# A change to a kernel

A Trainium2 kernel in Tile for eight cores. Each change is traced through the code before it is run; then its result is given, and at the end why.

## The inputs

From the reference program:

~~~python
D_MODEL = 1024
BATCH = 1
SEQ = 512
DEPTH = 2
D_FF = 2816
EPS = 1e-6
FOURIER_GROUPS = 8
FOURIER_GROUP_DIM = 128
FOURIER_WIDTH = FOURIER_GROUPS * FOURIER_GROUP_DIM
DIL_PAIRS = ((128, 1), (512, 4), (2048, 16))
DIL_HEADS_PER_GROUP = 2
DIL_HEAD_DIM = 64
DIL_HEADS = DIL_HEADS_PER_GROUP * len(DIL_PAIRS)
DIL_WIDTH = DIL_HEADS * DIL_HEAD_DIM
DIL_OUT_WIDTH = DIL_HEADS_PER_GROUP * DIL_HEAD_DIM
DIFF_HEADS = 4
DIFF_HEAD_DIM = 64
DIFF_QK_WIDTH = DIFF_HEADS * 2 * DIFF_HEAD_DIM
DIFF_V_DIM = 2 * DIFF_HEAD_DIM
DIFF_V_WIDTH = DIFF_HEADS * DIFF_V_DIM
SUBLN_EPS = 1e-5
Q_BLOCK = 128
IN_WIDTH = FOURIER_WIDTH + 3 * DIL_WIDTH + 2 * DIFF_QK_WIDTH + DIFF_V_WIDTH
N_BRANCHES = 3
NUM_BUCKETS = 32
MAX_DISTANCE = 1024
N_BIAS_HEADS = DIL_HEADS + DIFF_HEADS
NEG_INF = -1e30
kernel_name = "hybrid_gated_fourier_dilated_diff_encoder"
_drawn_inputs = setup_float32
def setup_float32(seed: int = 0) -> dict:
    key = jax.random.key(0)
    ks = jax.random.split(key, 26)
    def nrm(k, shape, fan_in):
        return jax.random.normal(k, shape, jnp.float32) * (fan_in ** -0.5)
    def gain(k, shape):
        return 1.0 + 0.05 * jax.random.normal(k, shape, jnp.float32)
    L = DEPTH
    return {
        "x": jax.random.normal(ks[0], (BATCH, SEQ, D_MODEL), jnp.float32),
        "g_ffn1": gain(ks[1], (L, D_MODEL)),
        "w_ffn1_gate": nrm(ks[2], (L, D_MODEL, D_FF), D_MODEL),
        "w_ffn1_up": nrm(ks[3], (L, D_MODEL, D_FF), D_MODEL),
        "w_ffn1_down": nrm(ks[4], (L, D_FF, D_MODEL), D_FF),
        "g_mix": gain(ks[5], (L, D_MODEL)),
        "w_in": nrm(ks[6], (L, D_MODEL, IN_WIDTH), D_MODEL),
        "w_gate": nrm(ks[7], (L, D_MODEL, N_BRANCHES * D_MODEL), D_MODEL),
        "b_gate": 0.02 * jax.random.normal(ks[8], (L, N_BRANCHES * D_MODEL), jnp.float32),
        "w_br_a": nrm(ks[9], (L, FOURIER_WIDTH, D_MODEL), FOURIER_WIDTH),
        "w_br_b": nrm(ks[10], (L, DIL_OUT_WIDTH, D_MODEL), DIL_OUT_WIDTH),
        "w_br_c": nrm(ks[11], (L, DIFF_V_WIDTH, D_MODEL), DIFF_V_WIDTH),
        "w_out": nrm(ks[12], (L, D_MODEL, D_MODEL), D_MODEL),
        "lam_q1": 0.1 * jax.random.normal(ks[13], (L, DIFF_HEAD_DIM), jnp.float32),
        "lam_k1": 0.1 * jax.random.normal(ks[14], (L, DIFF_HEAD_DIM), jnp.float32),
        "lam_q2": 0.1 * jax.random.normal(ks[15], (L, DIFF_HEAD_DIM), jnp.float32),
        "lam_k2": 0.1 * jax.random.normal(ks[16], (L, DIFF_HEAD_DIM), jnp.float32),
        "subln_g": gain(ks[17], (L, DIFF_V_DIM)),
        "rel_bias": 0.5 * jax.random.normal(ks[18], (NUM_BUCKETS, N_BIAS_HEADS), jnp.float32),
        "g_ffn2": gain(ks[19], (L, D_MODEL)),
        "w_ffn2_gate": nrm(ks[20], (L, D_MODEL, D_FF), D_MODEL),
        "w_ffn2_up": nrm(ks[21], (L, D_MODEL, D_FF), D_MODEL),
        "w_ffn2_down": nrm(ks[22], (L, D_FF, D_MODEL), D_FF),
        "g_final": gain(ks[23], (D_MODEL,)),
    }
def setup_float32(seed=0):
    import zlib
    import numpy as np
    out = dict(_drawn_inputs(seed))
    spreads = {}
    factors = {'b_gate': 8.0, 'lam_q1': 3.32, 'lam_k1': 2.879, 'lam_q2': 3.246, 'lam_k2': 3.84}
    for name, (base, spread) in spreads.items():
        noise = np.random.default_rng([zlib.crc32(name.encode()), seed]).standard_normal(out[name].shape)
        drawn = base * np.exp(spread * noise) if base else spread * noise
        out[name] = __import__('jax').numpy.asarray(drawn.astype(out[name].dtype))
    for name, factor in factors.items():
        out[name] = (out[name] * factor).astype(out[name].dtype)
    return out
def setup_inputs():
    return {k: jnp.asarray(v).astype(jnp.bfloat16) for k, v in setup_float32(0).items()}
~~~

## The kernel

This version passes the check below. Parts that the changes do not touch are left out, as marked.

~~~python
import math
import numpy as np
import ml_dtypes
import concourse.bass as bass
from concourse import mybir
BF = mybir.dt.bfloat16
F32 = mybir.dt.float32
I32 = mybir.dt.int32
ACT = mybir.ActivationFunctionType
ALU = mybir.AluOpType
AX = mybir.AxisListType
GROUPS = [list(range(8))]
ALLC = ("core_a", "core_b", "hbm")
S, D, DFF, L = 512, 1024, 2816, 2
FL = DFF // 8
NH = 2
TW = 32
NEG = -1e30
LEAD = 2.0
WARM = {(1, 1, 0): 12, (4, 1, 0): 12, (5, 1, 0): 4, (5, 1, 16): 6}
SPLIT = {"1": (1, 1), "2": (1, 1), "4": (1, 1), "5": (0, 1), "last": (1, 1)}
WARM0 = 20
FFN_PRIO = {"silu": (9,), "ffn": (7, 9, 5, 0), "back": (8, 6, 7), "yp": (3,), "order": (4, 3, 0, 0), "start": (5, 3, 8, 6, 2)}
SUM_ON_DVE = {"0": (0, 0), "2": (1, 1), "3": (0, 0)}
ORDERS = [
    ((0, 0), (0, 1), (1, 0), (2, 0), (1, 1), (2, 1)),
    ((0, 0), (1, 0), (0, 1), (2, 0), (1, 1), (2, 1)),
    ((0, 0), (0, 1), (1, 0), (1, 1), (2, 0), (2, 1)),
    ((0, 0), (1, 0), (2, 0), (0, 1), (1, 1), (2, 1)),
]
PRIO = [
    {
        "spread": (0, 2), "kq": (8, 0), "diff": (2, 0), "kv0": (7, 6), "four_in": (2, 1),
# ... lines 34 to 43 left out
def input_shard_spec():
    return {
        "w_ffn1_gate": (None, None, ALLC),
        "w_ffn1_up": (None, None, ALLC),
        "w_ffn1_down": (None, ALLC, None),
        "w_ffn2_gate": (None, None, ALLC),
        "w_ffn2_up": (None, None, ALLC),
        "w_ffn2_down": (None, ALLC, None),
        "w_out": (None, ALLC, None),
    }
class Sched:
    LAT = {"PE": 0.2, "ACT": 0.2, "DVE": 0.14, "POOL": 0.0, "DMA": 0.7, "LD": 2.0, "ST": 1.0}
    def __init__(self):
        self.free = {e: 0.0 for e in self.LAT}
        self.tasks, self.ev, self.n = [], {}, 0
        self.slots = {"g": [0.0] * 8}
        self.cur = None
        self.t = 0.0
    def spawn(self, gen, prio, at=0.0):
        t = {"k": (prio, self.n), "gen": gen, "ready": at, "pend": at, "op": None, "ev": None, "same": None}
        self.n += 1
        self.tasks.append(t)
        self.advance(t)
    def rel(self, pool):
        t = self.cur
        self.slots[pool].append(max(t["ready"], t["pend"]))
    def advance(self, t):
        while True:
            self.cur = t
            try:
                r = next(t["gen"])
            except StopIteration:
                self.tasks.remove(t)
                return
            if r[0] == "ev":
                if r[1] not in self.ev:
                    t["ev"], t["op"] = r[1], None
                    return
                t["ready"] = max(t["ready"], self.ev[r[1]])
            elif r[0] == "set":
                t["ready"] = max(t["ready"], t["pend"])
                self.ev[r[1]] = t["ready"]
                t["same"] = None
                for o in list(self.tasks):
                    if o["ev"] == r[1]:
                        o["ev"] = None
                        o["ready"] = max(o["ready"], self.ev[r[1]])
                        self.advance(o)
                self.cur = t
            elif r[0] == "spawn":
                self.spawn(r[1], r[2], max(t["ready"], t["pend"]))
                self.cur = t
            elif r[0] == "join":
                t["ready"] = max(t["ready"], t["pend"])
            else:
                t["op"] = r
                return
    def start(self, t):
        e = t["op"][0]
        ready = t["ready"]
        if e == "PE" and t["same"] == "PE":
            ready -= self.LAT["PE"]
        s = max(ready, self.free["DMA" if e == "LD" else e])
        for f in t["op"][2:]:
            if f in self.slots:
                if not self.slots[f]:
                    return None
                s = max(s, min(self.slots[f]))
        return s
    def run(self):
        while self.tasks:
            best, key = None, None
            for t in self.tasks:
                if t["op"] is None:
                    continue
                s = self.start(t)
                if s is not None and (key is None or (round(s, 2), t["k"]) < key):
                    best, key = t, (round(s, 2), t["k"])
            t, s = best, self.start(best)
# ... lines 123 to 126 left out
            self.t = s
            self.free["DMA" if e == "LD" else e] = s + dur
            done = s + dur + self.LAT[e]
            t["pend"] = max(t["pend"], done)
            if "nw" in flags:
                t["same"] = None
                t["ready"] = max(t["ready"], s)
            else:
                t["ready"], t["same"] = done, e
            t["op"] = None
            self.advance(t)
def PE(cols, *flags):
    return ("PE", cols / 1950.0, *flags)
def A(n, *flags):
    return ("ACT", 0.06 + n * 0.00084, *flags)
def V(n, *flags):
    return ("DVE", 0.07 + n * 0.00103, *flags)
def EV(*name):
    return ("ev", name)
def SET(*name):
    return ("set", name)
def _bucket(rel):
    rel = np.asarray(rel)
    half, max_exact = 16, 8
    ret = np.where(rel > 0, half, 0)
    n = np.abs(rel)
    nf = np.maximum(n, 1).astype(np.float32)
    large = max_exact + (
        np.log(nf / np.float32(max_exact)) / np.float32(math.log(1024 / max_exact)) * np.float32(half - max_exact)
    ).astype(np.int32)
    large = np.minimum(large, half - 1)
    return ret + np.where(n < max_exact, n, large)
def _consts():
    b16 = ml_dtypes.bfloat16
# ... lines 161 to 164 left out
    g = np.arange(128)
    ang = 2 * np.pi * ((g[:, None] * g[None, :]) % 128) / 128
    cg = np.concatenate([np.cos(ang), np.sin(ang)], 1) / 16
    s = np.arange(512)
    ang = 2 * np.pi * ((s[:, None] * s[None, :257]) % 512) / 512
    cs = np.stack([np.cos(ang), -np.sin(ang)], 0) / 16
    cs[1, :, 256] = 0.0
    cs = cs.reshape(2, 4, 128, 257).transpose(2, 0, 1, 3).reshape(128, 2056)
    def seg(dist, valid, n):
        oh = np.zeros((33, n), np.float32)
        bk = _bucket(dist)
        for j in range(len(dist)):
            if valid[j]:
                oh[bk[j], j] = 1.0
            else:
                oh[32, j] = NEG
        return oh
    d = np.arange(1024) - 511
    oh_d = seg(d, np.ones(1024, bool), 1024)
# ... lines 184 to 188 left out
    oh = np.concatenate([oh_d, oh_0, oh_1, oh_2], 1)
    return eye.astype(b16), cg.astype(b16), cs.astype(b16), oh.astype(b16)
def kernel(tc, ins, outs):
    nc = tc.nc
    x_in, out = ins["x"], outs[0]
    eye_np, cg_np, cs_np, oh_np = _consts()
    eye_d = nc.inline_tensor(eye_np, name="c_eye")
# ... lines 196 to 198 left out
    sp = nc.sync
    pid = sp.partition_id()
    vpid = nc.vector.partition_id()
    tpar = nc.tensor.partition_id() % 2
    from contextlib import ExitStack
    sc = Sched()
    issued = []
    sends = []
    def exchange(dst, src, stream, **pattern):
        with tc.collective(replica_groups=GROUPS, shared_outs=[dst], sems=1, stream=stream) as c:
            inc = c.remote_dma_broadcast_einops(dst, src, remote_sem=c.sems[0], **pattern)
            if sends:
                tc.add_manual_dep(
                    c.last_trigger.ins, sends[-1].ins.name,
                    mybir.DependencyInfo(mybir.DependencyClass.NoSync, mybir.DependencyReason.DATA),
                    reason="order of sends",
                )
            sends.append(c.last_trigger)
            c.wait_inc(c.sems[0], inc, acquire=[dst])
    def mm(out, lhsT, rhs, start, stop):
        issued.append((sc.t, nc.tensor.matmul(out, lhsT=lhsT, rhs=rhs, start=start, stop=stop)))
    def tr(out, in_, idn):
        issued.append((sc.t, nc.tensor.transpose(out, in_, idn)))
    with ExitStack() as es:
# ... lines 223 to 226 left out
        dp = es.enter_context(tc.tile_pool(name="dram", bufs=1, space=bass.MemoryType.DRAM))
        ps = es.enter_context(tc.psum_pool(name="ps", bufs=8))
        def ct(name, shape, dt=BF):
            return cp.tile(shape, dt, name=name)
        def gps(shape=(128, 512), dt=F32):
            return ps.tile(list(shape), dt, name="g")
        dps = tps = gps
        xt = ap.tile([128, 4, 1024], BF, name="xt", tag="ux")
        for b in range(2):
# ... lines 236 to 238 left out
        sp.dma_start(out=eye[:], in_=eye_d[:])
        ident, rev, ones = eye[:, 0:128], eye[:, 128:256], eye[:, 256:384]
        grow = ct("grow", [48, 128])
        gfirst = ct("gfirst", [16, 128])
        nc.scalar.dma_start(out=gfirst[:], in_=ins["g_ffn1"].rearrange("l (c p) -> (l c) p", p=128))
        gpid = nc.gpsimd.partition_id()
        nc.gpsimd.dma_start(out=grow[0:16, :], in_=ins["g_mix"].rearrange("l (c p) -> (l c) p", p=128))
        nc.gpsimd.dma_start(out=grow[16:32, :], in_=ins["g_ffn2"].rearrange("l (c p) -> (l c) p", p=128))
        nc.gpsimd.dma_start(out=grow[32:40, :], in_=ins["g_final"].rearrange("(c p) -> c p", p=128))
        nc.gpsimd.dma_start(out=grow[40:42, :], in_=ins["subln_g"][:, :])
        nc.gpsimd.dma_start(
            out=grow[42:48, :],
            in_=ins["b_gate"].rearrange("l (b n) -> (l b) n", b=3)[:, bass.ds(gpid * 128, 128)],
        )
        xrow = ct("xrow", [64, 1024])
        OH0, OH1, OH2, OHE = 896, 1920, 2176, 2432
        oh = ct("oh", [33, OHE])
        rb = ct("rb", [33, 4])
        lamr = ct("lamr", [1, 4, 128])
        cg = ct("cg", [128, 256])
        cs = ct("cs", [128, 2, 4, 257])
        nc.vector.memset(rb[:], 1.0)
        idle = ct("idle", [128, 256])
        nc.vector.memset(idle[:], 0.0)
        epsc = {}
        for eps in (1e-6, 1e-5):
            epsc[eps] = ct(f"eps{len(epsc)}", [128, 1], F32)
            nc.vector.memset(epsc[eps][:], eps)
        W = {}
        chain, paced = [], [False]
        def wdma(out, in_):
            d = sp.dma_start(out=out, in_=in_)
            chain.append(d)
            if not paced[0]:
                if len(chain) > 8:
                    tc.add_manual_dep(
                        d.ins, chain[-4].ins.name,
                        mybir.DependencyInfo(mybir.DependencyClass.Sync, mybir.DependencyReason.DATA),
                        reason="load pacing",
                    )
                return
            while len(issued) > 1 and issued[1][0] < sc.t - LEAD:
                issued.pop(0)
            if issued and issued[0][0] < sc.t - LEAD:
                tc.add_manual_dep(
                    d.ins, issued[0][1].ins.name,
                    mybir.DependencyInfo(mybir.DependencyClass.Sync, mybir.DependencyReason.DATA),
                    reason="load pacing",
                )
        def piece(nbytes, run, out, in_):
            yield ("LD", nbytes / (360e3 if run >= 512 else 180e3), "nw")
            wdma(out, in_)
        def load_ffn(l, i):
            wg = wp.tile([128, 8, FL], BF, name="wg", bufs=2)
            wu = wp.tile([128, 8, FL], BF, name="wu", bufs=2)
            wd = wp.tile([128, 3, 1024], BF, name="wd", bufs=2)
            W["ffn", l, i] = (wg, wu, wd)
            n = 2 if (l, i) != (0, 1) else 4
            for c in range(0, 8, n):
                for t, nm in ((wg, "gate"), (wu, "up")):
                    src = ins[f"w_ffn{i}_{nm}"][l].rearrange("(c p) n -> p c n", p=128)
                    yield from piece(128 * n * FL * 2, 704, t[:, c:c + n], src[:, c:c + n])
            yield SET("wgu", l, i)
            if (l, i) == (0, 1):
                for b in range(2, 4):
                    yield from piece(256e3, 2048, xt[:, b], x_in[0, b * 128:(b + 1) * 128, :])
                yield SET("x1")
            src = ins[f"w_ffn{i}_down"][l]
            for c in range(2):
                yield from piece(256e3, 2048, wd[:, c, :], src[c * 128:(c + 1) * 128])
            yield from piece(192e3, 2048, wd[0:96, 2, :], src[256:352])
            yield SET("wd", l, i)
        def load_tables():
            for h in range(NH):
                yield from piece(64e3, 2048, xrow[h * 32:(h + 1) * 32, :], x_in[0, bass.ds(pid * 32 + h * 256, 32), :])
            yield SET("xrow")
            par = pid % 2
            cls = pid % 4
            yield from piece(60e3, 2048, oh[:, 0:OH0], oh_d[:, bass.ds((1 - par) * 128, 896)])
            yield from piece(60e3, 2048, oh[:, OH0:OH1], oh_d[:, bass.ds((3 - cls) + 1024, 1024)])
            yield from piece(30e3, 2048, oh[:, OH1:OHE], oh_d[:, 2052:2564])
            for j, hx in enumerate((pid // 2 + 6, pid // 4, pid // 4 + 2, pid // 4 + 4)):
                yield from piece(60e3, 2048, rb[0:32, j:j + 1], ins["rel_bias"][:, bass.ds(hx, 1)])
            for j, nm in enumerate(("lam_q1", "lam_k1", "lam_q2", "lam_k2")):
                yield from piece(60e3, 2048, lamr[:, j, :], ins[nm].rearrange("(o l) n -> o (l n)", o=1))
            yield SET("tab")
        def load_mix(l):
            wi = ins["w_in"][l]
            def cols(dst, off, n):
                step = 4 if n == 128 else 8
                for c in range(0, 8, step):
                    yield from piece(
                        step * n * 256, n * 2, dst[:, c:c + step],
                        wi[c * 128:(c + step) * 128, bass.ds(off, n)].rearrange("(c p) n -> p c n", p=128),
                    )
            hd = pid // 2
            sl = pid // 4
            w = {}
            W["mix", l] = w
            wk = w["k"] = wp.tile([128, 8, 128], BF, name="wk")
            yield from cols(wk[:], hd * 128 + C4, 128)
            wq = w["q"] = wp.tile([128, 8, 128], BF, name="wq")
            yield from cols(wq[:], hd * 128 + C3, 128)
            yield SET("wkq", l)
            wv = w["v"] = wp.tile([128, 8, 128], BF, name="wv")
            yield from cols(wv[:], hd * 128 + C5, 128)
            yield SET("wv", l)
            wb = w["b"] = wp.tile([128, 8, 576], BF, name="wb")
            offs = (C1, C2, C0, C0 + 128, C0 + 256, C1 + 128, C1 + 256, C2 + 128, C2 + 256)
            for j in range(2):
                yield from cols(wb[:, :, j * 64:(j + 1) * 64], sl * 64 + offs[j], 64)
            yield SET("wk0", l)
            wf = w["f"] = wp.tile([128, 8, 128], BF, name="wf")
            yield from cols(wf[:], pid * 128, 128)
            yield SET("wf", l)
            wgt = w["g"] = wp.tile([128, 3, 8, 128], BF, name="wgt")
            for b in range(3):
                for c in (0, 4):
                    yield from piece(
                        128e3, 256, wgt[:, b, c:c + 4],
                        ins["w_gate"][l][c * 128:c * 128 + 512, bass.ds(pid * 128 + b * 1024, 128)]
                        .rearrange("(c p) n -> p c n", p=128),
                    )
                yield SET("wg", l, b)
            for j in range(2, 9):
                yield from cols(wb[:, :, j * 64:(j + 1) * 64], sl * 64 + offs[j], 64)
            yield SET("wb", l)
            if l == 0:
                yield from piece(64e3, 512, cg[:], cg_d[:])
                for a in range(2):
                    yield from piece(263e3, 2056, cs[:, a].rearrange("p b c -> p (b c)"), cs_d[:, a * 1028:(a + 1) * 1028])
            yield SET("cs", l)
            wa = w["a"] = wp.tile([128, 8, 128], BF, name="wa")
            for c in (0, 4):
                yield from piece(
                    128e3, 256, wa[:, c:c + 4],
                    ins["w_br_a"][l][c * 128:c * 128 + 512, bass.ds(pid * 128, 128)].rearrange("(c p) n -> p c n", p=128),
                )
            wbb = w["bb"] = wp.tile([64, 2, 128], BF, name="wbb")
            yield from piece(32e3, 256, wbb[:], ins["w_br_b"][l][:, bass.ds(pid * 128, 128)].rearrange("(c p) n -> p c n", p=64))
            wc = w["c"] = wp.tile([128, 4, 128], BF, name="wc")
            yield from piece(128e3, 256, wc[:], ins["w_br_c"][l][:, bass.ds(pid * 128, 128)].rearrange("(c p) n -> p c n", p=128))
            wo = w["o"] = wp.tile([128, 1, 1024], BF, name="wo")
            yield from piece(256e3, 2048, wo[:, 0, :], ins["w_out"][l])
            yield SET("wo", l)
        def loader():
            yield from load_ffn(0, 1)
            yield from load_tables()
            yield from load_mix(0)
            paced[0] = True
            yield from load_ffn(0, 2)
            yield EV("ffndone", 0)
            yield from load_ffn(1, 1)
            yield EV("mixdone", 0)
            yield from load_mix(1)
            yield EV("ffndone", 2)
            yield from load_ffn(1, 2)
        gT = ct("gT", [128, 64], F32)
        bgh = ct("bgh", [128, 6], F32)
        u_all = xp.tile([128, NH, 8, 8, TW], BF, name="u")
        xo = {}
        def rsqrt(dst, src, scale, eps, shape, nm):
            yield ("ACT", 2 * (0.15 + shape[1] * 0.00084) + 0.1)
            v = ap.tile(shape, F32, name=nm + "v")
            nc.scalar.activation(out=v[:], in_=src, func=ACT.Ln, scale=scale, bias=epsc[eps][0:shape[0]])
            nc.scalar.activation(out=dst, in_=v[:], func=ACT.Exp, scale=-0.5)
        def sigmoid(e, n):
            yield ("DVE", 0.2)
            nc.vector.tensor_scalar_min(out=e, in0=e, scalar1=1e16)
            yield A(n)
            nc.scalar.activation(out=e, in_=e, func=ACT.Ln, bias=1.0)
            yield A(n)
            nc.scalar.activation(out=e, in_=e, func=ACT.Exp, scale=-1.0)
        def start_gains():
            yield PE(64, "g")
            p = gps([128, 16], BF)
            tr(p[:], gfirst[:], eye[0:16, 0:16])
            yield V(16)
            nc.vector.tensor_copy(out=gT[:, 0:16], in_=p[:])
            sc.rel("g")
            yield SET("gT")
        def more_gains():
            yield PE(64, "g")
            p = gps([128, 48], BF)
            tr(p[:], grow[:], eye[0:48, 0:48])
            yield V(48)
            nc.vector.tensor_copy(out=gT[:, 16:64], in_=p[:])
            sc.rel("g")
            yield V(6)
            nc.vector.tensor_scalar(out=bgh[:], in0=gT[:, 58:64], scalar1=-1.0, scalar2=None, op0=ALU.mult)
        def first_norm(h):
            if h == 1:
                yield EV("x1")
            ss = ap.tile([128, 2], F32, name=f"fss{h}")
            j0 = ap.tile([128, 1024], BF, name=f"junk{h}", tag="tg0" if h == 0 else "tg2")
            j1 = ap.tile([128, 1024], BF, name=f"junkb{h}", tag="tg1" if h == 0 else "rc0s")
            xs = xt[:, 2 * h:2 * h + 2]
            yield ("ACT", 1.0, "nw")
            nc.scalar.activation(out=j0[:], in_=xs[:, 0], func=ACT.Square, accum_out=ss[:, 0:1])
            yield V(1024)
            nc.vector.tensor_tensor_reduce(
                out=j1[:], in0=xs[:, 1], in1=xs[:, 1], scale=1.0, scalar=0.0, op0=ALU.mult, op1=ALU.add, accum_out=ss[:, 1:2]
            )
            yield ("join",)
            r = ap.tile([128, 2], F32, name=f"fr{h}")
            yield from rsqrt(r[:], ss[:], 1.0 / D, 1e-6, [128, 2], f"fs{h}")
            for b in range(2):
                yield ("DVE", 0.4, "nw") if b == 0 else ("DVE", 0.4)
                nc.vector.tensor_scalar(out=xs[:, b], in0=xs[:, b], scalar1=r[:, b:b + 1], scalar2=None, op0=ALU.mult)
            yield EV("gT")
            for c2 in range(4):
# ... lines 450 to 455 left out
                def evac(pt, c2):
                    for c in range(2):
                        cc = c2 * 2 + c
                        src = pt[:, c].rearrange("p b (r w) -> p (b r) w", w=TW)
                        if c2 % 2 == 0:
                            yield A(256, "nw")
                            nc.scalar.activation(out=u_all[:, h, :, cc, :], in_=src, func=ACT.Copy, scale=gT[:, cc:cc + 1])
                        else:
                            yield V(256, "nw")
                            nc.vector.tensor_scalar(out=u_all[:, h, :, cc, :], in0=src, scalar1=gT[:, cc:cc + 1], scalar2=None, op0=ALU.mult)
                    sc.rel("g")
                    yield SET("fe", h, c2)
# ... lines 468 to 471 left out
        def own_x():
            yield EV("xrow")
            yield PE(512, "g")
            xps = tps([128, 8, 64], BF)
            for c in range(8):
                tr(xps[:, c, :], xrow[:, c * 128:(c + 1) * 128], eye[0:64, 0:64])
            for h in range(NH):
                yield V(256, "nw")
                xo[-1, h] = ap.tile([128, 8, TW], F32, name=f"xo{h}", bufs=2)
                nc.vector.tensor_copy(out=xo[-1, h][:], in_=xps[:, :, h * TW:(h + 1) * TW])
            sc.rel("g")
            yield SET("own")
        GROW = [0, 16, 32, 8, 24, 40, 48]
        def u_part(h, w0, wn):
            return u_all[:, h].rearrange("p r c w -> p (r c w)")[:, 64 * w0:64 * (w0 + wn)].rearrange("p (r c w) -> p r c w", r=8, c=8)
        def parts(stage, h):
            return ((0, TW // 2), (TW // 2, TW // 2)) if SPLIT.get(str(stage), (0, 0))[h] else ((0, TW),)
        def backs(h, kt, wd, scale, stage):
            yp = ap.tile([128, 64 * TW], BF, name=f"yp{h}")
            rc = xp.tile([128, 64 * TW], BF, name=f"rc{h}")
            for w0, wn in parts(stage, h):
                part = [t[:, 64 * w0:64 * (w0 + wn)].rearrange("p (s c w) -> p s c w", s=8, c=8) for t in (yp, rc)]
                yield ("spawn", back(h, kt, wd, scale, stage, w0, wn, *part), 0)
        def back(h, kt, wd, scale, stage, w0, wn, yp, rc):
            part = "" if wn == TW else f"w{w0}"
            ws = slice(w0, w0 + wn)
            n = len(kt)
            def evac(c, k, pd, on_dve):
                dst = yp[:, :, c:c + k, :].rearrange("p s c w -> p c s w")
                if on_dve:
                    yield V(8 * wn * k)
                    nc.vector.tensor_copy(out=dst, in_=pd[:])
                else:
                    yield A(8 * wn * k)
                    nc.scalar.copy(out=dst, in_=pd[:])
                sc.rel("g")
                yield SET("yp", stage, h, w0, c)
            chunks = ((0, 2, 0), (2, 2, 0), (4, 2, 0), (6, 1, 0), (7, 1, 1)) if wn == TW else ((0, 2, 0), (2, 2, 1), (4, 2, 0), (6, 2, 1))
            for c, k, on_dve in chunks:
                yield PE(8 * wn * n * k, "g")
                pd = gps([128, k, 8, wn])
                for ci in range(k):
                    for j, (ht, rows) in enumerate(kt):
                        mm(
                            pd[:, ci], wd[0:rows, j, (c + ci) * 128:(c + ci + 1) * 128],
                            ht.rearrange("p (s w) -> p s w", w=TW)[:, :, ws], j == 0, j == n - 1,
                        )
                yield ("spawn", evac(c, k, pd, on_dve), FFN_PRIO["yp"][0])
            for c, _, _ in chunks:
                yield EV("yp", stage, h, w0, c)
            yield ("POOL", 0.6)
            exchange(
                rc.rearrange("p s c w -> p s (c w)"), yp.rearrange("p s c w -> p s (c w)"), f"s{h}{part}",
                rearrange="R p S f -> S p R f",
            )
            warm = WARM.get((stage, h, w0), 0)
            if warm:
                yield PE(0, "g", "nw")
                sm = tps([128, 8, wn])
                yield ("spawn", keep_warm(sm[:].rearrange("p c w -> p (c w)"), warm, "warm", stage, h, w0), 9)
            yield ("DMA", 1.46 * wn / TW)
            yield SET("a2a", stage, h, w0)
            on_dve = SUM_ON_DVE.get(str(stage), (0, 0))[h]
            if on_dve:
                quads = [ap.tile([128, 2, 8, wn], F32, name=f"quad{q}", tag=f"tg{q}") for q in range(2)]
                for q in range(2):
                    yield V(16 * wn, "nw")
                    nc.vector.tensor_tensor(out=quads[q][:], in0=rc[:, 4 * q:4 * q + 2], in1=rc[:, 4 * q + 2:4 * q + 4], op=ALU.add)
                yield V(16 * wn)
                nc.vector.tensor_tensor(out=quads[0][:], in0=quads[0][:], in1=quads[1][:], op=ALU.add)
                yield V(8 * wn)
                sm = quads[0][:, 0]
                nc.vector.tensor_tensor(out=sm, in0=sm, in1=quads[0][:, 1], op=ALU.add)
            else:
                if warm:
                    yield EV("warm", stage, h, w0)
                    yield PE(64 * wn)
                else:
                    yield PE(64 * wn, "g")
                    sm = tps([128, 8, wn])
                for r in range(8):
                    mm(sm[:], ident, rc[:, r], r == 0 and not warm, r == 7)
                sm = sm[:]
            yield EV("own")
            yield V(8 * wn)
            if (stage, h) not in xo:
                xo[stage, h] = ap.tile([128, 8, TW], F32, name=f"xo{h}", bufs=2)
            xn = xo[stage, h][:, :, ws]
            nc.vector.scalar_tensor_tensor(
                out=xn, in0=sm, scalar=scale, in1=xo[stage - 1, h][:, :, ws], op0=ALU.mult, op1=ALU.add
            )
            if not on_dve:
                sc.rel("g")
            g0 = GROW[stage + 1]
            xg = ap.tile([128, 8, wn], F32, name=f"xg{h}{part}")
            yield V(8 * wn, "nw")
            nc.vector.tensor_tensor(
                out=xg[:], in0=xn, in1=gT[:, g0:g0 + 8].unsqueeze(2).broadcast_to([128, 8, wn]), op=ALU.mult
            )
            yield A(8 * wn)
            sq = ap.tile([128, 8, wn], BF, name=f"sq{h}{part}")
            nc.scalar.activation(out=sq[:], in_=xn, func=ACT.Square)
            yield PE(16 * wn, "g")
            ss = tps([128, wn])
            for c in range(8):
                mm(ss[:], ones, sq[:, c, :], c == 0, c == 7)
            r = ap.tile([128, wn], F32, name=f"r{h}{part}")
            yield from rsqrt(r[:], ss[:], 1.0 / D, 1e-6, [128, wn], f"rs{h}{part}")
            sc.rel("g")
            yield V(8 * wn)
            if stage < 5:
                xb = ap.tile([128, 8, wn], BF, name=f"xn{h}{part}")
                nc.vector.tensor_tensor(
                    out=xb[:], in0=xg[:], in1=r[:].unsqueeze(1).broadcast_to([128, 8, wn]), op=ALU.mult
                )
                yield ("POOL", 0.6)
                exchange(
                    u_part(h, w0, wn).rearrange("p r c w -> p r (c w)"), xb[:].rearrange("p c w -> p (c w)"), f"s{h}{part}",
                    repeat="R p f -> S p R f",
                )
                yield ("DMA", 1.46 * wn / TW)
                yield SET("u", stage + 1, h, w0)
                return
            xb = ap.tile([128, 2, wn, 4], BF, name=f"xl{h}{part}")
            nc.vector.tensor_tensor(
                out=xb[:].rearrange("p q w j -> p j q w"), in0=xg[:].rearrange("p (j q) w -> p j q w", q=2),
                in1=r[:].unsqueeze(1).unsqueeze(1).broadcast_to([128, 4, 2, wn]), op=ALU.mult,
            )
            m = 4 * wn
            yield PE(256, "g")
            pf = tps([m, 2, 128], BF)
            for q in range(2):
                tr(pf[:, q, :], xb[:, q].rearrange("p w j -> p (w j)"), ident)
            yield V(256)
            fin = ap.tile([m, 256], BF, name=f"fin{h}{part}")
            nc.vector.tensor_copy(out=fin[:], in_=pf[:].rearrange("p c f -> p (c f)"))
            sc.rel("g")
            if h == 0 and SPLIT["last"][0]:
                yield EV("a2a", stage, 1, parts(stage, 1)[-1][0])
            yield ("POOL", 0.6)
            rf = xp.tile([m, 8, 256], BF, name=f"rf{h}{part}", tag={0: "rA0", TW // 2: "rA1"}.get(h * (w0 + TW // 2), "rf"))
# ... lines 613 to 615 left out
            nc.sync.dma_start(
                out=out[0, h * 256:(h + 1) * 256].rearrange("(r p) (j d) -> (p j) r d", p=TW, j=4)[4 * w0:4 * (w0 + wn)],
                in_=rf[:],
            )
            yield ("DMA", 1.46 * wn / TW)
        def ffn(l, i, stage):
            if stage == 0:
                yield PE(0, "g", "nw")
                first_p = gps([128, 256])
                yield ("spawn", keep_warm(first_p[:], WARM0, "warm0"), 9)
                yield EV("warm0")
            for h in range(NH):
                for w0, _ in parts(stage - 1, h):
                    yield EV("u", stage, h, w0)
                yield EV("wgu", l, i)
                wg, wu, wd = W["ffn", l, i]
                hT = ap.tile([128, 3, 256], BF, name=f"hT{h}")
                def silu(f, m, pg, pu):
                    yield A(256)
                    th = ap.tile([128, 256], F32, name="th", bufs=3)
# ... lines 636 to 638 left out
                    sl = ap.tile([128, 256], F32, name="sl", bufs=3)
# ... lines 640 to 647 left out
                def moving(c):
                    if len(parts(stage - 1, h)) == 1:
                        return u_all[:, h, :, c, :]
                    two = u_all[:, h].rearrange("p r c w -> p (r c w)").rearrange("p (q r c w) -> p q r c w", q=2, r=8, c=8)
                    return two[:, :, :, c, :].rearrange("p q r w -> p r q w")
# ... lines 653 to 675 left out
        def keep_warm(p, n, *event):
            for j in range(n):
                yield PE(256, "nw")
                mm(p, idle[:, 0:128], idle[:, 0:p.shape[-1]], j == 0, False)
            yield SET(*event)
        HD = ct("HD", [128, 2, 512])
        HB = ct("HB", [128, 768])
        lamb = ct("lamb", [128, 2], F32)
        def tables():
            yield EV("tab")
            wrow = ap.tile([1, OHE], BF, name="wrow")
# ... lines 687 to 694 left out
            scr = dp.tile([1, OHE], BF, name="scr")
            nc.sync.dma_start(out=scr[:], in_=wrow[:])
            base = scr[:]
            def hankel(off, step, n):
                return bass.AP(tensor=base.tensor, offset=base.offset + off, ap=[[step, 128], [1, n]])
# ... lines 700 to 741 left out
        def add_bias(lg, nb, low):
            nc.vector.tensor_tensor_reduce(
                out=lg[:], in0=lg[:], in1=nb, scale=1.0, scalar=3e38, op0=ALU.add, op1=ALU.min, accum_out=low
            )
        def mixer(l, stage):
            yield EV("u", stage, 0, 0)
            ux = ap.tile([128, 8, 512], BF, name="ux", tag="ux")
            uc = ap.tile([128, 8, 128], BF, name="uc")
            kT = ap.tile([128, 512], BF, name="kT")
            qT = ap.tile([128, 2, 128], BF, name="qT")
            k0 = ap.tile([128, 512], BF, name="k0")
            vB = ap.tile([128, 6, 64], BF, name="vB")
            vD = ap.tile([128, 4, 128], BF, name="vD")
            fT = ap.tile([128, 512], BF, name="fT")
            Bm = ap.tile([128, 4, 256], BF, name="Bm")
            tg = [ap.tile([128, 512], F32, name=f"tg{b}") for b in range(3)]
            mT = ap.tile([128, 512], BF, name="mT")
            rA = [xp.tile([128, 8, 256], BF, name=f"rA{h}") for h in range(NH)]
            rB = xp.tile([64, 8, 128], BF, name="rB")
            rC = [xp.tile([128, 8, 128], BF, name=f"rC{h}") for h in range(NH)]
            vcls = vpid % 4
            w = W["mix", l]
            def proj(wt, h, m=128):
                p = dps([128, 256])
                for c in range(8):
                    mm(p[0:m], wt[:, c], u_all[:, h, :, c, :], c == 0, c == 7)
                return p
# ... lines 769 to 790 left out
                def ek(p):
                    yield A(256)
                    nc.scalar.copy(out=kT[:, h * 256:(h + 1) * 256], in_=p[:])
                    sc.rel("g")
                    yield SET("kT", l, h)
# ... lines 796 to 804 left out
            def vals(h):
                yield EV("wv", l)
                for j in range(2 * h, 2 * h + 2):
# ... lines 808 to 810 left out
                    for c in range(8):
                        mm(pv[:], ux[:, c, j * 128:(j + 1) * 128], w["v"][:, c, :], c == 0, c == 7)
                    def ev(j, pv):
                        yield V(128)
                        nc.vector.tensor_copy(out=vD[:, j, :], in_=pv[:])
                        sc.rel("g")
                        yield SET("v", l, j)
                    yield ("spawn", ev(j, pv), PRIO[l]["vals"][h])
            def four_in(h):
                yield EV("u", stage, h, 0)
                yield EV("wf", l)
                yield PE(2048, "g")
                p = proj(w["f"], h)
                yield A(256)
                nc.scalar.copy(out=fT[:, h * 256:(h + 1) * 256], in_=p[:])
                sc.rel("g")
                yield SET("fT", l, h)
# ... lines 828 to 851 left out
                    def eg(b, p):
                        yield A(256)
                        nc.scalar.activation(
                            out=tg[b][:, h * 256:(h + 1) * 256], in_=p[:], func=ACT.Exp, scale=-1.0,
                            bias=bgh[:, 3 * l + b:3 * l + b + 1],
                        )
                        sc.rel("g")
                        yield from sigmoid(tg[b][:, h * 256:(h + 1) * 256], 256)
                        yield SET("tg", l, h, b)
                    yield ("spawn", eg(b, p), 5)
            def diff(jq):
# ... lines 863 to 870 left out
                dg = ap.tile([128, 2, 128], BF, name="dg", bufs=2)
                Ps = [ap.tile([128, 512], BF, name=f"P{m}", bufs=2) for m in range(2)]
                def soft(m, lg):
                    yield V(512)
                    mx = ap.tile([128, 1], F32, name=f"mx{m}", bufs=2)
                    add_bias(lg, HD[:, jq], mx[:])
                    yield A(720)
                    sm = ap.tile([128, 1], F32, name=f"sm{m}", bufs=2)
# ... lines 879 to 881 left out
                    rc = ap.tile([128, 1], F32, name=f"rcp{m}", bufs=2)
# ... lines 883 to 898 left out
                aT = ap.tile([128, 4, 128], BF, name="aT", bufs=2)
                def ea(k, pt):
                    if k == 0:
                        yield V(256)
                        nc.vector.tensor_copy(out=aT[:, 0:2], in_=pt[:])
                    else:
                        yield A(256)
                        nc.scalar.copy(out=aT[:, 2:4], in_=pt[:])
                    sc.rel("g")
                    yield SET("aT", l, jq, k)
# ... lines 909 to 925 left out
                sqd = ap.tile([128, 128], F32, name="sqd")
                ssd = ap.tile([128, 1], F32, name=f"ssd{jq}")
                nc.scalar.activation(out=sqd[:], in_=po[:], func=ACT.Square, accum_out=ssd[:])
                rr = ap.tile([128, 1], F32, name=f"rr{jq}")
                yield from rsqrt(rr[:], ssd[:], 1.0 / 128, 1e-5, [128, 1], f"sl{jq}")
                yield V(180)
                on = ap.tile([128, 128], BF, name="on", bufs=2)
# ... lines 933 to 938 left out
                oT = ap.tile([128, 128], BF, name="oT", bufs=2)
# ... lines 940 to 947 left out
            def merge(jq):
# ... lines 949 to 952 left out
                def gated(p, b, nm):
                    t = ap.tile([128, 256], F32, name=nm, bufs=2)
                    nc.vector.tensor_tensor(out=t[:], in0=p[:], in1=tg[b][:, hs], op=ALU.mult)
                    sc.rel("g")
                    return t
# ... lines 958 to 972 left out
                m02 = ap.tile([128, 256], F32, name="m02", bufs=2)
# ... lines 974 to 990 left out
            qk = ap.tile([128, 3, 128], BF, name="qk")
# ... lines 992 to 1028 left out
            def dil():
# ... lines 1030 to 1038 left out
                mx2 = ap.tile([128, 3], F32, name="mx2")
# ... lines 1040 to 1048 left out
                    def mxj(j, lg, a, n):
                        yield V(n)
                        add_bias(lg, HB[:, a:a + n], mx2[:, j:j + 1])
                        yield SET("mx", l, j)
# ... lines 1053 to 1056 left out
                mxb = ap.tile([128, 1], F32, name="mxb")
                nc.vector.tensor_reduce(out=mxb[:], in_=mx2[:], axis=AX.X, op=ALU.min)
                PB = ap.tile([128, 768], BF, name="PB")
                sb2 = ap.tile([128, 3], F32, name="sb2")
# ... lines 1061 to 1065 left out
                sbs = ap.tile([128, 1], F32, name="sbs")
                nc.vector.reduce_sum(out=sbs[:], in_=sb2[:], axis=AX.X)
                yield V(1)
                rbs = ap.tile([128, 1], F32, name="rbs")
                nc.vector.reciprocal(out=rbs[:], in_=sbs[:])
                yield V(128)
                dgb = ap.tile([128, 128], BF, name="dgb")
                nc.vector.tensor_scalar(out=dgb[:], in0=ident, scalar1=rbs[:], scalar2=None, op0=ALU.mult)
                PT = ap.tile([128, 6, 128], BF, name="PT")
# ... lines 1075 to 1079 left out
                    def ep(a, n, pt):
                        if a == 0:
                            yield A(n * 128)
                            nc.scalar.copy(out=PT[:, a:a + n, :], in_=pt[:])
                        else:
                            yield V(n * 128)
                            nc.vector.tensor_copy(out=PT[:, a:a + n, :], in_=pt[:])
                        sc.rel("g")
                        yield SET("PT", l, a)
# ... lines 1089 to 1099 left out
                yb = ap.tile([64, 128], BF, name="yb")
# ... lines 1101 to 1106 left out
            def channels(h):
                yield EV("fT", l, h)
                yield EV("cs", l)
                yield PE(512, "g")
                pb = gps([128, 2, 256])
                for ji in range(2):
                    j = h * 2 + ji
                    mm(pb[:, ji], fT[:, j * 128:(j + 1) * 128], cg[:], True, True)
                yield A(512)
                nc.scalar.copy(out=Bm[:, h * 2:h * 2 + 2, :], in_=pb[:])
                sc.rel("g")
                yield SET("Bm", l, h)
            def positions():
# ... lines 1120 to 1122 left out
                for q in (1, 0):
# ... lines 1124 to 1127 left out
                    if q == 1:
                        def es(py):
                            yield A(257)
                            nc.scalar.copy(out=sn[:], in_=py[:])
                            sc.rel("g")
                            yield SET("sn", l)
                        sn = ap.tile([128, 257], F32, name="sn")
                        yield ("spawn", es(py), PRIO[l]["positions"][0])
                yield EV("sn", l)
                for h in range(NH):
                    yield V(256)
                    ya = ap.tile([128, 256], BF, name=f"ya{h}")
# ... lines 1140 to 1145 left out
            def send_a(h, ya):
                yield ("POOL", 0.6)
                exchange(rA[h][:], ya[:], f"a{h}", repeat="R p f -> S p R f")
                yield ("DMA", 1.46)
                yield SET("rA", l, h)
# ... lines 1151 to 1172 left out
~~~

## The check

Each version is built for the chip and then run in the instruction-level simulator with its race detector on. The run must end, and the outputs must be finite and agree with the reference within bounds. A version can fail by a data race, a semaphore race, a deadlock, NaN or inf, wrong values, a read of memory that it has not written, or a refusal by the build. The simulator fills memory that was never written with NaN and refuses most reads of bytes that still belong to an earlier tile. Tile gives a tile its slot at its first write; tiles of one tag take their slots in the order in which the code first writes them, while other ready work may be reordered; a deadlock over slots is found when the kernel is built.

## Change 1, to the kernel above

~~~diff
--- before.py
+++ after.py
@@ -20,8 +20,7 @@
 WARM = {(1, 1, 0): 12, (4, 1, 0): 12, (5, 1, 0): 4, (5, 1, 16): 6}
 SPLIT = {"1": (1, 1), "2": (1, 1), "4": (1, 1), "5": (0, 1), "last": (1, 1)}
 WARM0 = 20
-FFN_PRIO = {"silu": (9,), "ffn": (7, 9, 5, 0), "back": (8, 6, 7), "yp": (3,), "order": (4, 3, 0, 0), "start": (5, 3, 8, 6, 2)}
-SUM_ON_DVE = {"0": (0, 0), "2": (1, 1), "3": (0, 0)}
+FFN_PRIO = {"silu": (9,), "ffn": (7, 9, 5, 0), "back": (8, 6, 7), "yp": (3,), "order": (4, 3, 0, 0), "start": (5, 3, 2, 3, 1)}
 ORDERS = [
     ((0, 0), (0, 1), (1, 0), (2, 0), (1, 1), (2, 1)),
     ((0, 0), (1, 0), (0, 1), (2, 0), (1, 1), (2, 1)),
@@ -80,10 +79,11 @@
                     t["ev"], t["op"] = r[1], None
                     return
                 t["ready"] = max(t["ready"], self.ev[r[1]])
-            elif r[0] == "set":
-                t["ready"] = max(t["ready"], t["pend"])
-                self.ev[r[1]] = t["ready"]
-                t["same"] = None
+            elif r[0] in ("set", "post"):
+                self.ev[r[1]] = max(t["ready"], t["pend"])
+                if r[0] == "set":
+                    t["ready"] = self.ev[r[1]]
+                    t["same"] = None
                 for o in list(self.tasks):
                     if o["ev"] == r[1]:
                         o["ev"] = None
@@ -145,6 +145,8 @@
     return ("ev", name)
 def SET(*name):
     return ("set", name)
+def POST(*name):
+    return ("post", name)
 def _bucket(rel):
     rel = np.asarray(rel)
     half, max_exact = 16, 8
@@ -258,6 +260,10 @@
         cg = ct("cg", [128, 256])
         cs = ct("cs", [128, 2, 4, 257])
         nc.vector.memset(rb[:], 1.0)
+        for j, hx in enumerate((gpid // 2 + 6, gpid // 4, gpid // 4 + 2, gpid // 4 + 4)):
+            nc.gpsimd.dma_start(out=rb[0:32, j:j + 1], in_=ins["rel_bias"][:, bass.ds(hx, 1)])
+        for j, nm in enumerate(("lam_q1", "lam_k1", "lam_q2", "lam_k2")):
+            nc.gpsimd.dma_start(out=lamr[:, j, :], in_=ins[nm].rearrange("(o l) n -> o (l n)", o=1))
         idle = ct("idle", [128, 256])
         nc.vector.memset(idle[:], 0.0)
         epsc = {}
@@ -298,30 +304,26 @@
                 for t, nm in ((wg, "gate"), (wu, "up")):
                     src = ins[f"w_ffn{i}_{nm}"][l].rearrange("(c p) n -> p c n", p=128)
                     yield from piece(128 * n * FL * 2, 704, t[:, c:c + n], src[:, c:c + n])
-            yield SET("wgu", l, i)
+            yield POST("wgu", l, i)
             if (l, i) == (0, 1):
                 for b in range(2, 4):
                     yield from piece(256e3, 2048, xt[:, b], x_in[0, b * 128:(b + 1) * 128, :])
-                yield SET("x1")
+                yield POST("x1")
             src = ins[f"w_ffn{i}_down"][l]
             for c in range(2):
                 yield from piece(256e3, 2048, wd[:, c, :], src[c * 128:(c + 1) * 128])
             yield from piece(192e3, 2048, wd[0:96, 2, :], src[256:352])
-            yield SET("wd", l, i)
+            yield POST("wd", l, i)
         def load_tables():
             for h in range(NH):
                 yield from piece(64e3, 2048, xrow[h * 32:(h + 1) * 32, :], x_in[0, bass.ds(pid * 32 + h * 256, 32), :])
-            yield SET("xrow")
+            yield POST("xrow")
             par = pid % 2
             cls = pid % 4
             yield from piece(60e3, 2048, oh[:, 0:OH0], oh_d[:, bass.ds((1 - par) * 128, 896)])
             yield from piece(60e3, 2048, oh[:, OH0:OH1], oh_d[:, bass.ds((3 - cls) + 1024, 1024)])
             yield from piece(30e3, 2048, oh[:, OH1:OHE], oh_d[:, 2052:2564])
-            for j, hx in enumerate((pid // 2 + 6, pid // 4, pid // 4 + 2, pid // 4 + 4)):
-                yield from piece(60e3, 2048, rb[0:32, j:j + 1], ins["rel_bias"][:, bass.ds(hx, 1)])
-            for j, nm in enumerate(("lam_q1", "lam_k1", "lam_q2", "lam_k2")):
-                yield from piece(60e3, 2048, lamr[:, j, :], ins[nm].rearrange("(o l) n -> o (l n)", o=1))
-            yield SET("tab")
+            yield POST("tab")
         def load_mix(l):
             wi = ins["w_in"][l]
             def cols(dst, off, n):
@@ -339,18 +341,18 @@
             yield from cols(wk[:], hd * 128 + C4, 128)
             wq = w["q"] = wp.tile([128, 8, 128], BF, name="wq")
             yield from cols(wq[:], hd * 128 + C3, 128)
-            yield SET("wkq", l)
+            yield POST("wkq", l)
             wv = w["v"] = wp.tile([128, 8, 128], BF, name="wv")
             yield from cols(wv[:], hd * 128 + C5, 128)
-            yield SET("wv", l)
+            yield POST("wv", l)
             wb = w["b"] = wp.tile([128, 8, 576], BF, name="wb")
             offs = (C1, C2, C0, C0 + 128, C0 + 256, C1 + 128, C1 + 256, C2 + 128, C2 + 256)
             for j in range(2):
                 yield from cols(wb[:, :, j * 64:(j + 1) * 64], sl * 64 + offs[j], 64)
-            yield SET("wk0", l)
+            yield POST("wk0", l)
             wf = w["f"] = wp.tile([128, 8, 128], BF, name="wf")
             yield from cols(wf[:], pid * 128, 128)
-            yield SET("wf", l)
+            yield POST("wf", l)
             wgt = w["g"] = wp.tile([128, 3, 8, 128], BF, name="wgt")
             for b in range(3):
                 for c in (0, 4):
@@ -359,15 +361,15 @@
                         ins["w_gate"][l][c * 128:c * 128 + 512, bass.ds(pid * 128 + b * 1024, 128)]
                         .rearrange("(c p) n -> p c n", p=128),
                     )
-                yield SET("wg", l, b)
+                yield POST("wg", l, b)
             for j in range(2, 9):
                 yield from cols(wb[:, :, j * 64:(j + 1) * 64], sl * 64 + offs[j], 64)
-            yield SET("wb", l)
+            yield POST("wb", l)
             if l == 0:
                 yield from piece(64e3, 512, cg[:], cg_d[:])
                 for a in range(2):
                     yield from piece(263e3, 2056, cs[:, a].rearrange("p b c -> p (b c)"), cs_d[:, a * 1028:(a + 1) * 1028])
-            yield SET("cs", l)
+            yield POST("cs", l)
             wa = w["a"] = wp.tile([128, 8, 128], BF, name="wa")
             for c in (0, 4):
                 yield from piece(
@@ -380,7 +382,7 @@
             yield from piece(128e3, 256, wc[:], ins["w_br_c"][l][:, bass.ds(pid * 128, 128)].rearrange("(c p) n -> p c n", p=128))
             wo = w["o"] = wp.tile([128, 1, 1024], BF, name="wo")
             yield from piece(256e3, 2048, wo[:, 0, :], ins["w_out"][l])
-            yield SET("wo", l)
+            yield POST("wo", l)
         def loader():
             yield from load_ffn(0, 1)
             yield from load_tables()
@@ -531,37 +533,23 @@
                 yield ("spawn", keep_warm(sm[:].rearrange("p c w -> p (c w)"), warm, "warm", stage, h, w0), 9)
             yield ("DMA", 1.46 * wn / TW)
             yield SET("a2a", stage, h, w0)
-            on_dve = SUM_ON_DVE.get(str(stage), (0, 0))[h]
-            if on_dve:
-                quads = [ap.tile([128, 2, 8, wn], F32, name=f"quad{q}", tag=f"tg{q}") for q in range(2)]
-                for q in range(2):
-                    yield V(16 * wn, "nw")
-                    nc.vector.tensor_tensor(out=quads[q][:], in0=rc[:, 4 * q:4 * q + 2], in1=rc[:, 4 * q + 2:4 * q + 4], op=ALU.add)
-                yield V(16 * wn)
-                nc.vector.tensor_tensor(out=quads[0][:], in0=quads[0][:], in1=quads[1][:], op=ALU.add)
-                yield V(8 * wn)
-                sm = quads[0][:, 0]
-                nc.vector.tensor_tensor(out=sm, in0=sm, in1=quads[0][:, 1], op=ALU.add)
+            if warm:
+                yield EV("warm", stage, h, w0)
+                yield PE(64 * wn)
             else:
-                if warm:
-                    yield EV("warm", stage, h, w0)
-                    yield PE(64 * wn)
-                else:
-                    yield PE(64 * wn, "g")
-                    sm = tps([128, 8, wn])
-                for r in range(8):
-                    mm(sm[:], ident, rc[:, r], r == 0 and not warm, r == 7)
-                sm = sm[:]
+                yield PE(64 * wn, "g")
+                sm = tps([128, 8, wn])
+            for r in range(8):
+                mm(sm[:], ident, rc[:, r], r == 0 and not warm, r == 7)
             yield EV("own")
             yield V(8 * wn)
             if (stage, h) not in xo:
                 xo[stage, h] = ap.tile([128, 8, TW], F32, name=f"xo{h}", bufs=2)
             xn = xo[stage, h][:, :, ws]
             nc.vector.scalar_tensor_tensor(
-                out=xn, in0=sm, scalar=scale, in1=xo[stage - 1, h][:, :, ws], op0=ALU.mult, op1=ALU.add
+                out=xn, in0=sm[:], scalar=scale, in1=xo[stage - 1, h][:, :, ws], op0=ALU.mult, op1=ALU.add
             )
-            if not on_dve:
-                sc.rel("g")
+            sc.rel("g")
             g0 = GROW[stage + 1]
             xg = ap.tile([128, 8, wn], F32, name=f"xg{h}{part}")
             yield V(8 * wn, "nw")
~~~

### Trace

1. The hunks, in order.
 - Hunk 1 changes three of the five `FFN_PRIO["start"]` numbers and deletes `SUM_ON_DVE`.
 - Hunks 2 and 3 add a "post" record to `Sched.advance`, and `POST`.
 - Hunk 4 adds eight `nc.gpsimd.dma_start` calls into `rb` and `lamr`, after `rb`'s memset.
 - Hunks 5 to 7 turn the loader's `SET`s into `POST`s and drop the eight sync loads of `rb` and `lamr`.
 - Hunk 8 removes the DVE sum in `back` (tiles `quad0`, `quad1`, tags `tg0`, `tg1`), leaving the PE sum into a "g" PSUM tile.

2. Priorities. The lines that index `FFN_PRIO["start"]` are left out. The tuple still has five entries, so any index that worked still works. In `run`, the key is `(round(s, 2), t["k"])`: start time comes first, and priority breaks ties. The effect is confined to emission order. `more_gains` sets no event, yet `back` at stage 0 reads `gT[:, 16:24]` through `GROW[1] = 16`. Could that read now be emitted before the write? The three changed numbers all fall (8 to 2, 6 to 3, 2 to 1), so no starting task gets a worse number. `more_gains` needs only `PE(64, "g")` and two DVE steps, while stage 0's `back` comes after the norm, 20 warm-up matmuls of 256 columns at priority 9, and a whole FFN. Which entry belongs to `more_gains` is not printed; on the visible timing it is emitted far earlier.

3. "post" by hand. `piece` yields `("LD", dur, "nw")`, and `wdma` runs when the generator resumes; only then does it reach `POST`. `start` gives s; `run` sets `pend = max(pend, s + dur + 2.0)`, and with "nw" leaves `ready = s`. `POST` then stores `self.ev[name] = max(ready, pend)`, the arrival of the last piece. Waiters get that time; the loader keeps `ready = s` and goes on. Could a consumer be emitted ahead of the load? A waiter is held by `if r[1] not in self.ev`, and that key appears only after every `wdma` call of the group. Tile therefore sees write before read and makes the real semaphore itself; `Sched` only chooses Python order.

4. The branch's control flow. `r[0] in ("set", "post")` leaves the waiter loop common, ending with `self.cur = t`, so a later `rel` charges the right task. A late waiter takes `t["ready"] = max(t["ready"], self.ev[r[1]])`. Nothing falls through to `t["op"] = r`.

5. Can the loader now run too far ahead and want a slot that is still in use? First trip: `load_ffn(0, 1)` fills slot 0 of `wg`, `wu`, `wd` (`bufs=2`). Middle: `load_mix(0)` makes first tiles of each name, and `load_ffn(0, 2)` takes slot 1. The third `wg` is behind `yield EV("ffndone", 0)`, the second mix set behind `EV("mixdone", 0)`, the fourth `wg` behind `EV("ffndone", 2)`. These gates are unchanged `EV`s, so overtaking likely reaches no slot whose readers are not emitted. The lines that set those events are left out and untouched.

6. Load pacing. Before `paced[0]`, load n past the eighth depends on `chain[-4]`, three loads earlier; dropping eight entries moves which load that is, always backwards. After it, the dependency is on `issued[0][1]`, a matmul already emitted. Every added edge points to an earlier instruction, so pacing closes no cycle by itself.

7. The moved loads. `gpid = nc.gpsimd.partition_id()` stands above them and already feeds `bass.ds(gpid * 128, 128)` on the same queue. Indices: core 7 gives 7//2+6 = 9, 1, 3, 5; core 0 gives 6, 0, 2, 4. `rel_bias` has 6+4 = 10 columns, so all are in bounds. Shapes [32, 1] into `rb[0:32, j:j+1]` and [1, 128] into `lamr[:, j, :]` match, all bf16, so no cast.

8. Does the memset overwrite `rb` after the DMA? `nc.vector.memset(rb[:], 1.0)` is written just above, so Tile sees a write after a write on the same bytes and orders them; row 32 keeps 1.0. The Trainium skill's DMA page says two DMAs on one queue are not ordered; these four name disjoint columns, and the four `lamr` writes disjoint rows of 128, so none needs the others' order.

9. `tables()` waits on `EV("tab")`, now posted after the `oh` pieces only. Its reads of `rb` and `lamr` come later in program order than the gpsimd DMAs emitted in the preamble, so Tile attaches waits on those DMAs. Python names are unchanged, and every column 0..3 and row 0..3 is written.

10. The sum. The deleted table set "2" to (1, 1) and everything else to 0, so only stage 2 changes. `WARM` has no stage 2 key: `warm = 0`, and the branch is `yield PE(64 * wn, "g")` with `sm = tps([128, 8, wn])`. `SPLIT["2"]` is (1, 1), so wn = 16: 128 fp32 columns, 512 bytes in one 2 KiB bank. For r = 0, start is True; r = 1..6 accumulate; r = 7 stops. No stale sum can enter. `ident` is [128, 128] bf16 and `rc[:, r]` is [128, 8, 16] bf16: legal for the PE, same element order c, w as `sm`. The result is an fp32 sum of eight blocks times 1.0, so the values differ only in addition order.

11. `in0=sm[:]`: does each path leave a tile in `sm`? With warm, `sm = tps(...)` was made before `keep_warm`, whose j == 0 matmul starts the group with zeros; `start` is then False for r = 0. Without warm it is made in the else branch. The DVE instruction has one PSUM input, the other being `xo` in SBUF; the PSUM page's limit of one holds.

12. PSUM slots. Each "g" taken, by `PE(64 * wn, "g")` or by the warm `PE(0, "g", "nw")`, meets the now unconditional `sc.rel("g")`. Up to four extra short tenures arise at stage 2. While `sm` is held the task waits for `EV("own")`, set long before at stage 0, and asks for no second "g"; `ss` is requested after the release. `start` returns None when no slot is free, so emission never has more than eight live by its own count.

13. Removed waits. The quads' occupation of `tg0` and `tg1` between the two mixers disappears, loosening those tags; the mixer's `tg` tiles are 2 KiB against the quads' 1 KiB, so no size changes. Could a peer overwrite `rc` for stage 3 while PE reads stage 2? A peer needs this core's `u` part first, and that exchange's `xb` depends on `xn`, which depends on the PE sum. The chain holds for both 16-column parts.

14. Weighing. No fault was found. The riskiest new access is the stage 2 PE read of `rc` into a fresh bank, closed by `r == 0 and not warm` and by the exchange's `acquire=[dst]` ahead of it. What remains is that emission times shift throughout, and a single-buffered tag in the left-out lines could meet an order that cannot be built. The forecast is a pass, with a deadlock at build the least unlikely failure.

Verdict before the run: it passes the check (chance of passing: 86 in 100).

### Result

The version passed the check.

## Why change 1 passed

A near version deadlocked:

~~~text
concourse.bass_interp.DeadlockException: Deadlock detected!
Tile quad0_1712 (needed by I-1744, InstTensorTensor from kernel.py::542) is waiting for a slot of tag 'tg0' of pool 'act' (bufs=1); all of that tag's slots are held by quad0_1693.
If the tiles on a line above must be live at the same time, raise bufs= for their tag or give some of them another tag.
Core 0, ins I-1748, InstTensorScalarPtr from kernel.py::563 deadlocked waiting for instruction I-1744, InstTensorTensor from kernel.py::542 to start in instruction I-1748
[cut]
~~~

From that version to this one:

~~~diff
--- before.py
+++ after.py
@@ -22,5 +22,4 @@
 WARM0 = 20
 FFN_PRIO = {"silu": (9,), "ffn": (7, 9, 5, 0), "back": (8, 6, 7), "yp": (3,), "order": (4, 3, 0, 0), "start": (5, 3, 2, 3, 1)}
-SUM_ON_DVE = {"0": (0, 0), "2": (1, 1), "3": (0, 0)}
 ORDERS = [
     ((0, 0), (0, 1), (1, 0), (2, 0), (1, 1), (2, 1)),
@@ -535,25 +534,12 @@
             yield ("DMA", 1.46 * wn / TW)
             yield SET("a2a", stage, h, w0)
-            on_dve = SUM_ON_DVE.get(str(stage), (0, 0))[h]
-            if on_dve:
-                quads = [ap.tile([128, 2, 8, wn], F32, name=f"quad{q}", tag=f"tg{q}") for q in range(2)]
-                for q in range(2):
-                    yield V(16 * wn, "nw")
-                    nc.vector.tensor_tensor(out=quads[q][:], in0=rc[:, 4 * q:4 * q + 2], in1=rc[:, 4 * q + 2:4 * q + 4], op=ALU.add)
-                yield V(16 * wn)
-                nc.vector.tensor_tensor(out=quads[0][:], in0=quads[0][:], in1=quads[1][:], op=ALU.add)
-                yield V(8 * wn)
-                sm = quads[0][:, 0]
-                nc.vector.tensor_tensor(out=sm, in0=sm, in1=quads[0][:, 1], op=ALU.add)
+            if warm:
+                yield EV("warm", stage, h, w0)
+                yield PE(64 * wn)
             else:
-                if warm:
-                    yield EV("warm", stage, h, w0)
-                    yield PE(64 * wn)
-                else:
-                    yield PE(64 * wn, "g")
-                    sm = tps([128, 8, wn])
-                for r in range(8):
-                    mm(sm[:], ident, rc[:, r], r == 0 and not warm, r == 7)
-                sm = sm[:]
+                yield PE(64 * wn, "g")
+                sm = tps([128, 8, wn])
+            for r in range(8):
+                mm(sm[:], ident, rc[:, r], r == 0 and not warm, r == 7)
             yield EV("own")
             yield V(8 * wn)
@@ -562,8 +548,7 @@
             xn = xo[stage, h][:, :, ws]
             nc.vector.scalar_tensor_tensor(
-                out=xn, in0=sm, scalar=scale, in1=xo[stage - 1, h][:, :, ws], op0=ALU.mult, op1=ALU.add
+                out=xn, in0=sm[:], scalar=scale, in1=xo[stage - 1, h][:, :, ws], op0=ALU.mult, op1=ALU.add
             )
-            if not on_dve:
-                sc.rel("g")
+            sc.rel("g")
             g0 = GROW[stage + 1]
             xg = ap.tile([128, 8, wn], F32, name=f"xg{h}{part}")
~~~

The place most likely to break is the stage 2 sum in `back`. `SPLIT["2"]` is (1, 1), so four `back` tasks reach it, and `run` may interleave them.

In the near version the tasks of both h share tags `tg0` and `tg1`. The message gives `tg0` bufs=1. The slot of `quads[0]` stays held until `scalar_tensor_tensor` reads `sm = quads[0][:, 0]`, several yields after its first write. `Sched` models only `"g"`: `self.slots = {"g": [0.0] * 8}`. Nothing stops a second task from emitting its first quad add before the first task's read.

The message fits this: `quad0_1712`, needed by I-1744, waits for the slot of `quad0_1693`, while I-1748, a TensorScalarPtr, waits for I-1744 to start. I-1748 is likely the read that would free the slot. It was emitted later on VectorE. The rule, from the message and the stated check, is that a tile takes its slot at its first write, and a write that waits for its tag's only slot deadlocks if the read that would free that slot has to wait for that write to start.

This version sums in PSUM: `yield PE(64 * wn, "g")`, `tps(...)`, then `sc.rel("g")`. That tag has eight slots, and `start` returns None when none is free.

The original kernel has the quad lines too. Likely only its emission times kept them apart; the near version's `POST`, priorities and moved loads shift those. Which one tipped it: not run.

On a chip. No chip run of this version is shown, and a pass in the simulator leaves that open.

The trace in hindsight. The forecast was right. Steps 10 to 12 decided it: the stage 2 sum goes into a "g" tile that is released after its one reader.

Step 13 saw that the quads' hold on `tg0` and `tg1` "disappears, loosening those tags", but not that four interleaved parts could deadlock on them, so the main danger removed was only half named.

Step 1 is false: "Hunks 5 to 7" should be 5 to 8, and "Hunk 8 removes the DVE sum" should be hunk 9, since the diff has nine.

Step 2's claim that `more_gains` is emitted far earlier, and step 5's setting of the gate events, rested on left-out lines. The pass settles step 14's doubt about single-buffered tags at build for this emission order only.

To carry over. When a change shifts the emission order of tasks that share a bufs=1 tag, check whether the emitter's own model counts that tag's slots; if not, look for a second task's first write before the first task's last read on the same in-order engine.
